# A change to a kernel

A Trainium2 kernel in Tile for eight cores. Each change is traced through the code before it is run; then its result is given, and at the end why.

## The inputs

From the reference program:

~~~python
D_MODEL = 1024
BATCH = 1
SEQ = 512
DEPTH = 1
DEC_BATCH = 1
DEC_SEQ = 1024
PAST_LEN = 128
HEAD_DIM = 64
ATTN_HEADS = 8
ATTN_WIDTH = ATTN_HEADS * HEAD_DIM
DILATION_PATTERNS = ((128, 1), (512, 4), (2048, 16))
ATTN_BLOCK = 64
ROPE_THETA = 10000.0
GLA_HEADS = 4
GLA_DK = 64
GLA_DV = 128
GLA_KW = GLA_HEADS * GLA_DK
GLA_VW = GLA_HEADS * GLA_DV
GLA_GATE_RANK = 16
GLA_TAU = 16.0
GLA_CHUNK = 64
MIX_WIDTH = ATTN_WIDTH + GLA_VW
D_FF = -(-8 * D_MODEL // (3 * 256)) * 256
EPS = 1e-6
MASK_VALUE = -1e30
SPLIT_SIZES = (ATTN_WIDTH, ATTN_WIDTH, ATTN_WIDTH, GLA_KW, GLA_KW, GLA_VW, GLA_VW, GLA_GATE_RANK, GLA_GATE_RANK)
IN_COLS = sum(SPLIT_SIZES)
kernel_name = "hybrid_dilated_attn_gla_encoder"
_drawn_inputs = setup_float32
def setup_float32(seed: int = 0) -> dict:
    key = jax.random.key(0)
    ks = jax.random.split(key, 16)
    f32 = jnp.float32
    nrm = lambda k, shape, scale: jax.random.normal(k, shape, f32) * scale
    return {
        "x_prompt": nrm(ks[0], (BATCH, SEQ, D_MODEL), 1.0),
        "x_sample": nrm(ks[1], (DEC_BATCH, DEC_SEQ, D_MODEL), 1.0),
        "norm1_g": 1.0 + nrm(ks[2], (DEPTH, D_MODEL), 0.02),
        "w_in": nrm(ks[3], (DEPTH, D_MODEL, IN_COLS), D_MODEL ** -0.5),
        "gate_up_fwd": nrm(ks[4], (DEPTH, GLA_GATE_RANK, GLA_KW), GLA_GATE_RANK ** -0.5),
        "gate_bias_fwd": nrm(ks[5], (DEPTH, GLA_KW), 0.1),
        "gate_up_bwd": nrm(ks[6], (DEPTH, GLA_GATE_RANK, GLA_KW), GLA_GATE_RANK ** -0.5),
        "gate_bias_bwd": nrm(ks[7], (DEPTH, GLA_KW), 0.1),
        "gla_norm_g": 1.0 + nrm(ks[8], (DEPTH, GLA_VW), 0.02),
        "w_out": nrm(ks[9], (DEPTH, MIX_WIDTH, D_MODEL), MIX_WIDTH ** -0.5),
        "norm2_g": 1.0 + nrm(ks[10], (DEPTH, D_MODEL), 0.02),
        "w_gate": nrm(ks[11], (DEPTH, D_MODEL, D_FF), D_MODEL ** -0.5),
        "w_up": nrm(ks[12], (DEPTH, D_MODEL, D_FF), D_MODEL ** -0.5),
        "w_down": nrm(ks[13], (DEPTH, D_FF, D_MODEL), D_FF ** -0.5),
        "final_norm_g": 1.0 + nrm(ks[14], (D_MODEL,), 0.02),
    }
def setup_float32(seed=0):
    import zlib
    import numpy as np
    out = dict(_drawn_inputs(seed))
    spreads = {}
    factors = {'norm1_g': 3.055,
     'gate_bias_fwd': 3.949,
     'gate_bias_bwd': 4.168,
     'gla_norm_g': 6.898,
     'norm2_g': 4.208,
     'final_norm_g': 2.873}
    for name, (base, spread) in spreads.items():
        noise = np.random.default_rng([zlib.crc32(name.encode()), seed]).standard_normal(out[name].shape)
        drawn = base * np.exp(spread * noise) if base else spread * noise
        out[name] = jnp.asarray(drawn.astype(out[name].dtype))
    for name, factor in factors.items():
        out[name] = (out[name] * factor).astype(out[name].dtype)
    return out
def setup_inputs():
    return {k: jnp.asarray(v).astype(jnp.bfloat16) for k, v in setup_float32(0).items()}
~~~

## The kernel

This version passes the check below. Parts that the changes do not touch are left out, as marked.

~~~python
import numpy as np
import concourse.bass as bass
from concourse import mybir
from concourse.libnrt import (TRN2_NUM_CORES_PER_NODE, PhysicalAddress, get_dma_mask_from_physical,
                              logical_to_physical_core_id)
BF = mybir.dt.bfloat16
F32 = mybir.dt.float32
AF = mybir.ActivationFunctionType
OP = mybir.AluOpType
AX = mybir.AxisListType
EPS = 1e-6
NEG = -1e30
# ... lines 13 to 16 left out
    dst = logical_to_physical_core_id(arm.logical - rank, arm.node_id_4, trn_type="TRN2")
# ... lines 18 to 20 left out
    base = arm.logical - arm.logical % 8
# ... lines 22 to 28 left out
    rot = np.zeros((128, 128), np.float32)
    for base in (0, 64):
# ... lines 31 to 34 left out
    b1 = np.where(np.abs(w - s) <= 64, 0.0, NEG)
    b4 = np.zeros((2, 128, 256))
# ... lines 37 to 40 left out
        b4[h] = np.where(m == 0, NEG, np.log(np.maximum(m, 1)))
    b4 = b4.transpose(1, 0, 2).reshape(128, 512)
# ... lines 43 to 52 left out
    rope = []
# ... lines 54 to 59 left out
def kernel(tc, ins, outs):
# ... lines 61 to 69 left out
    grp = [list(range(8))]
    from contextlib import ExitStack
    es = ExitStack()
    with es:
        wt = es.enter_context(tc.sbuf_pool(name="wt", bufs=1))
        ps = es.enter_context(tc.psum_pool(name="ps", bufs=2))
        bp = es.enter_context(tc.sbuf_pool(name="bp", bufs=1))
        def bank(tag):
            return ps.tile([128, 512], F32, tag=tag, name=tag)
# ... lines 79 to 81 left out
        sendQ = at_([64, 8, 576], BF, W0, "sendQ")
        sendGV = at_([128, 8, 576], BF, W0 + 9216, "sendGV")
        wout = at_([128, 8, 1024], BF, W0, "wout")
# ... lines 85 to 89 left out
        off = X0
        for n, wd, c0 in (("q", 512, 0), ("k", 512, 512), ("v", 512, 1024), ("vg", 512, 2048), ("og", 512, 2560),
                          ("qg", 256, 1536), ("kg", 256, 1792)):
# ... lines 93 to 97 left out
        og = at_([128, 4, 192], F32, X0 + 45056, "og")
        osq = at_([128, 4, 192], BF, X0 + 48128, "osq")
        qT = at_([128, 1536], BF, D0, "qT")
        kT = at_([128, 1536], BF, D0 + 3072, "kT")
        vaT = at_([64, 1536], BF, D0 + 6144, "vaT")
        Vn = at_([128, 12, 128], BF, D0 + 9216, "Vn")
        Vc = at_([128, 12, 128], BF, D0 + 12288, "Vc")
        recvQ = at_([64, 8, 576], BF, D0 + 15360, "recvQ")
        st = at_([128, 16, 128], BF, G0 + 34816, "st")
        stT = at_([128, 4, 128], F32, G0 + 38912, "stT")
        sendG = at_([128, 8, 192], BF, G0 + 40960, "sendG")
# ... lines 109 to 114 left out
        kn = at_([128, 8, 128], BF, D0 + 33792, "kn")
        vgn = at_([128, 8, 128], BF, D0 + 35840, "vgn")
        knp = at_([64, 8, 128], BF, D0 + 37888, "knp")
        vgp = at_([64, 8, 128], BF, D0 + 39936, "vgp")
        wdn = [at_([128, 2, 1024], BF, D0 + 4096 * k, f"wdn{k}") for k in range(11)]
        csa = bp.tile([128, 256], BF, name="csa")
        csb = bp.tile([128, 896], BF, name="csb")
        ident, rot = csa[:, 0:128], csa[:, 128:256]
        b1, b4, fold = csb[:, 0:256], csb[:, 256:768], csb[:, 768:896]
        tri = bp.tile([128, 192], BF, name="tri")
        rope = bp.tile([128, 2, 192], BF, name="rope")
        gr = bp.tile([28, 128], BF, name="gr")
        gv = bp.tile([128, 28], F32, name="gv")
        g1, g2, gfin, gg = gv[:, 0:8], gv[:, 8:16], gv[:, 16:24], gv[:, 24:28]
        xo0 = bp.tile([128, 1024], BF, name="xo0")
        xo1 = bp.tile([64, 1024], BF, name="xo1")
        xnT = bp.tile([128, 8, 192], BF, name="xnT")
        smask = bp.tile([128, 4, 192], BF, name="smask")
        ones = bp.tile([128, 128], BF, name="ones")
        mhalf = bp.tile([128, 1], F32, name="mhalf")
        epst = bp.tile([128, 1], F32, name="epst")
        wr32 = bp.tile([128, 8, 32], BF, name="wr32")
        rT = bp.tile([65, 192], BF, name="rT")
        upz = bp.tile([65, 4, 192], BF, name="upz")
        sendD = bp.tile([128, 8, 2], F32, name="sendD")
        recvD = bp.tile([128, 8, 2], F32, name="recvD")
        sog = bp.tile([128, 4, 192], BF, name="sog")
        recvA = bp.tile([64, 8, 192], BF, name="recvA")
        recvG = bp.tile([128, 8, 192], BF, name="recvG")
        sendA = at_([64, 8, 192], BF, D0 + 41984, "sendA")
        rg = bp.tile([128, 4, 192], F32, name="rg")
        osg = bp.tile([128, 4, 192], BF, name="osg")
        mixG = bp.tile([128, 4, 192], BF, name="mixG")
# ... lines 148 to 151 left out
        nc.sync.dma_start(xo1[32:64, :], xp[bass.ds(480 - pid * 32, 32), :])
        nc.sync.dma_start(csa[:], t_const[:, 0:256])
        nc.sync.dma_start(gr[0:8, :], ins["norm1_g"][0].rearrange("(k p) -> k p", p=128))
        def load_wi(n, i):
            t, c = wi[n, i]
            return nc.sync.dma_start(t[:], w_in[:, :, c:c + 256])
        def after(dma, behind):
            tc.add_manual_dep(dma.ins, behind.ins.name, mybir.DependencyInfo(mybir.DependencyClass.Sync, mybir.DependencyReason.DATA),
                              reason="load behind the exchange")
        nc.vector.memset(ones[:], 1.0)
        nc.vector.memset(mhalf[:], -0.5)
        nc.vector.memset(epst[:], EPS)
        nc.vector.memset(upz[:], 0.0)
        nc.vector.memset(wr[:], 0.0)
        nc.vector.memset(rT[64:65, :], 1.0)
        nc.sync.dma_start(wr32[:], w_in[:, :, 3072:3104])
        load_wi("q", 0)
        for i, d in enumerate(("fwd", "bwd")):
            nc.sync.dma_start(upz[32 * i:32 * i + 16, :, 64 * i:64 * i + 64],
                              ins["gate_up_" + d][0].rearrange("r (h k) -> r h k", h=4))
            nc.sync.dma_start(upz[64:65, :, 64 * i:64 * i + 64], ins["gate_bias_" + d][0:1].rearrange("o (h k) -> o h k", h=4))
        load_wi("q", 1)
        nc.vector.tensor_copy(upz[:, :, 128:192], upz[:, :, 0:64])
        nc.sync.dma_start(rope[:].rearrange("p a t -> p (a t)"), t_rope[bass.ds(pid, 1)].rearrange("o p c -> p (o c)"))
        for n, i in (("vg", 0), ("vg", 1), ("qg", 0), ("kg", 0), ("k", 0), ("k", 1), ("v", 0), ("v", 1)):
# ... lines 177 to 179 left out
        for i, (n, k) in enumerate((("norm2_g", 8), ("final_norm_g", 8), ("gla_norm_g", 4))):
            v = ins[n] if n == "final_norm_g" else ins[n][0]
            nc.sync.dma_start(gr[8 * i + 8:8 * i + 8 + k, :], v.rearrange("(k p) -> k p", p=128))
        load_wi("og", 0)
        load_wi("og", 1)
        def load_gu(name, c):
            dst = (wg if name == "w_gate" else wu)[c]
            src = ins[name][0].rearrange("(k p) c -> p k c", p=128)
            for k in range(0, 8, 4):
                yield nc.sync.dma_start(dst[:, k:k + 4, :], src[:, k:k + 4, gcol[c]:gcol[c] + GW[c]])
        with tc.sbuf_pool(name="rot", bufs=2) as rp:
# ... lines 191 to 195 left out
            for i, (dg, n) in enumerate(((dg0, 128), (dg1, 64))):
                rs = rr[0:n, 2 + i:3 + i]
# ... lines 198 to 216 left out
            pg_ = ps.tile([128, 1024], BF, tag="tr", name="pg_")
# ... lines 218 to 235 left out
            def proj(n, i, tag="mm"):
                p = bank(tag)
                for e in range(2):
                    for k in range(8):
                        nc.tensor.matmul(p[:, e * 192:(e + 1) * 192], lhsT=wi[n, i][0][:, k, e * 128:(e + 1) * 128],
                                         rhs=xnT[:, k, :], start=k == 0, stop=k == 7)
                return p[:, 0:384].rearrange("p (e t) -> p e t", e=2)
# ... lines 243 to 249 left out
            for hp in range(2):
                hs = slice(2 * hp, 2 * hp + 2)
                pz = bank("s")
                for e in range(2):
                    for u, o, wd in ((0, 0, 128), (64, 128, 64)):
                        nc.tensor.matmul(pz[:, e * 192 + o:e * 192 + o + wd], lhsT=upz[:, hp * 2 + e, u:u + 128], rhs=rT[:, o:o + wd],
                                         start=True, stop=True)
                zv = pz[:, 0:384].rearrange("p (e t) -> p e t", e=2)
                nc.scalar.activation(la[:, hs, :], zv, AF.Abs)
                nc.vector.tensor_scalar(zm[:, hs, :], zv, 0.0, None, op0=OP.min)
                nc.scalar.activation(la[:, hs, :], la[:, hs, :], AF.Exp, scale=-1.0)
                nc.scalar.activation(la[:, hs, :], la[:, hs, :], AF.Ln, bias=1.0)
                nc.vector.tensor_tensor(la[:, hs, :], la[:, hs, :], zm[:, hs, :], op=OP.subtract)
                nc.vector.tensor_tensor_scan(cum[:, hs, :].rearrange("p h t -> p (h t)"), smask[:, hs, :].rearrange("p h t -> p (h t)"),
                                             la[:, hs, :].rearrange("p h t -> p (h t)"), 0.0, op0=OP.mult, op1=OP.add)
                nc.scalar.activation(ep[:, hs, :], cum[:, hs, :], AF.Exp, scale=-1.0 / 16)
                nc.scalar.activation(en[:, hs, :], cum[:, hs, :], AF.Exp, scale=1.0 / 16)
            for d in range(2):
# ... lines 268 to 295 stand in the diff
                nc.scalar.activation(sendGV[:, 4 * jp:4 * jp + 4:2, 384:576], pv, AF.Copy)
# ... lines 297 to 303 stand in the diff
                    for half, d, tok, o, wd in ((0, 0, slice(0, 128), 0, 128), (1, 0, slice(128, 192), 128, 64),
                                                (1, 1, REV[0][0], 0, 128), (0, 1, REV[1][0], 128, 64)):
# ... lines 306 to 311 stand in the diff
                cc.wait_inc(cc.sems[0], i0, acquire=[recvD[:]])
# ... lines 313 to 362 stand in the diff
                                     start=i == 0, stop=i == 3, skip_group_check=True)
# ... lines 364 to 439 stand in the diff
                    nc.tensor.transpose(pv[:, i * 64:(i + 1) * 64], vaT[:, t0 + i * 128:t0 + (i + 1) * 128], ident[0:64, 0:64])
                for r in range(4):
# ... lines 442 to 461 stand in the diff
                nc.vector.tensor_tensor(og[:, js, 128:192], recvG[:, 4 * jp:4 * jp + 4:2, 128:192], recvG[:, 4 * jp + 1:4 * jp + 4:2, 191:127:-1],
                                        op=OP.add)
                nc.scalar.activation(osq[:, js, :], og[:, js, :], AF.Square)
                p = bank("tr")
                nc.tensor.matmul(p[:, 0:384], lhsT=ones[:], rhs=osq[:, js, :], start=True, stop=True)
                rgv = rg[:, js, :]
                nc.scalar.activation(rgv, p[:, 0:384].rearrange("p (e t) -> p e t", e=2), AF.Ln, bias=epst[:], scale=1.0 / 128)
                nc.scalar.activation(rgv, rgv, AF.Exp, scale=-0.5)
                nc.gpsimd.tensor_tensor(osg[:, js, :], og[:, js, :], sog[:, js, :], op=OP.mult)
                nc.vector.tensor_tensor(mixG[:, js, :], osg[:, js, :], rg[:, js, :], op=OP.mult)
        with tc.sbuf_pool(name="sb", bufs=1) as sb, tc.sbuf_pool(name="sr", bufs=3) as sr:
            mixA = sb.tile([128, 4, 192], BF, name="mixA")
            nc.vector.tensor_copy(mixA[0:64], recvA[:, 0:8:2, :])
            nc.vector.tensor_copy(mixA[64:128], recvA[:, 1:8:2, :])
# ... lines 476 to 479 left out
            pss = bank("o")
            for mp in range(4):
                p = bank("mm" if mp % 2 == 0 else "s")
                for e in range(2):
                    m = mp * 2 + e
                    c = e * 192
                    nc.tensor.matmul(p[:, c:c + 128], lhsT=xo0[:, m * 128:(m + 1) * 128], rhs=ident, start=e == 0, stop=False,
                                     skip_group_check=True)
# ... lines 488 to 493 left out
                pv = p[:, 0:384].rearrange("p (e t) -> p e t", e=2)
# ... lines 495 to 538 left out
            with tc.collective(replica_groups=grp, shared_outs=[t[:] for t in gat], sems=3) as cc:
                for i in range(3):
# ... lines 541 to 546 left out
                    for k in range(22):
                        for n in range(2):
                            nc.tensor.matmul(y[64 * n:64 * n + 64, :], lhsT=act[:, k, tk], rhs=wdn[k // 2][:, k % 2, n * 512:(n + 1) * 512],
                                             start=False, stop=k == 21, skip_group_check=True)
                    nc.scalar.activation(jk[:], y[:], AF.Square, accum_out=ss[:, i:i + 1])
                    nc.vector.tensor_tensor(yg[i][:], y[:], gfp[:], op=OP.mult)
                    pf = bank("mm")
                    nc.tensor.matmul(pf[:, 0:1], lhsT=foldf[:], rhs=ss[:, i:i + 1], start=True, stop=True)
                    rv = ss[:, 4 + i:5 + i]
                    nc.vector.tensor_scalar(rv, pf[:, 0:1], 1.0 / 1024, EPS, op0=OP.mult, op1=OP.add)
                    nc.gpsimd.tensor_tensor(rv, rv, mhalf[:], op=OP.pow)
                    nc.vector.tensor_scalar(f[i][:], yg[i][:], rv, None, op0=OP.mult)
                    for arm in tc.SwitchCoreId([mybir.EngineType.Pool], n=2 * TRN2_NUM_CORES_PER_NODE):
                        rank, pa, mask = _route(arm)
                        cc.remote_dma(gat[i][:, rank, :], f[i][:], remote_sem=cc.sems[i], pid=pa.pnc, routing_id=pa.rid, dma_engine_mask=mask)
                        if rank == 0:
                            cc.wait_inc(cc.sems[i], _arrivals(arm), acquire=[gat[i][:]])
                    with tc.If(pid == 0):
                        for n in range(2):
                            ns = slice(512 * n, 512 * n + 512)
                            g = gat[i]
                            if i == 0:
                                nc.sync.dma_start(dsts[0][:, :, ns], g[64 * n:64 * n + 64])
                            elif i == 1:
                                nc.sync.dma_start(dsts[1][:, :, ns], g[64 * n:64 * n + 64, ::-1, :])
# ... lines 572 to 676 stand in the diff
~~~

## The check

Each version is built for the chip and then run in the instruction-level simulator with its race detector on. The run must end, and the outputs must be finite and agree with the reference within bounds. A version can fail by a data race, a semaphore race, a deadlock, NaN or inf, wrong values, a read of memory that it has not written, or a refusal by the build. The simulator fills memory that was never written with NaN and refuses most reads of bytes that still belong to an earlier tile. Tile gives a tile its slot at its first write; tiles of one tag take their slots in the order in which the code first writes them, while other ready work may be reordered; a deadlock over slots is found when the kernel is built.

## Change 1, to the kernel above

~~~diff
--- before.py
+++ after.py
@@ -268,28 +268,28 @@
                 rows = slice(64 * d, 64 * d + 64)
                 nc.vector.tensor_copy(sendD[rows, d:8:2, :], ep[rows, :, 63:128:64])
                 nc.vector.tensor_copy(sendD[rows, 1 - d:8:2, :], ep[rows, :, 159:192:32])
-            def attn_proj(n, col):
-                for jp in range(2):
-                    pv = proj(n, jp)
-                    if n != "v":
-                        qr = rp.tile([128, 384], BF, tag="qr", name="qr")
-                        qc = rp.tile([128, 384], BF, tag="qc", name="qc")
-                        qs = rp.tile([128, 384], BF, tag="qs", name="qs")
-                        nc.scalar.activation(qr[:].rearrange("p (e t) -> p e t", e=2), pv, AF.Copy)
-                        for dst, a in ((qc, 0), (qs, 1)):
-                            nc.vector.tensor_tensor(dst[:].rearrange("p (e t) -> p e t", e=2), qr[:].rearrange("p (e t) -> p e t", e=2),
-                                                    rope[:, a, :].unsqueeze(1).to_broadcast([128, 2, 192]), op=OP.mult)
-                        pr = bank("o")
-                        nc.tensor.matmul(pr[:, 0:384], lhsT=ident, rhs=qc[:], start=True, stop=False)
-                        nc.tensor.matmul(pr[:, 0:384], lhsT=rot, rhs=qs[:], start=False, stop=True)
-                        pv = pr[:, 0:384].rearrange("p (e t) -> p e t", e=2)
-                    for hh in range(2):
-                        dst = sendQ[:, 4 * jp + hh:4 * jp + hh + 3:2, col:col + 192]
-                        if n == "v" and hh:
-                            nc.vector.tensor_copy(dst, pv[64:128])
-                        else:
-                            nc.scalar.activation(dst, pv[64 * hh:64 * hh + 64], AF.Copy, scale=0.125 if n == "q" else 1.0)
-            attn_proj("q", 0)
+            t3 = lambda t: t[:].rearrange("p (e t) -> p e t", e=2)
+            def rope_mul(pv):
+                qr = rp.tile([128, 384], BF, tag="qr", name="qr")
+                cs = [rp.tile([128, 384], BF, tag=f"q{a}", name=f"q{a}") for a in range(2)]
+                nc.scalar.activation(t3(qr), pv, AF.Copy)
+                for a in range(2):
+                    nc.vector.tensor_tensor(t3(cs[a]), t3(qr), rope[:, a, :].unsqueeze(1).to_broadcast([128, 2, 192]), op=OP.mult)
+                return cs
+            def rope_add(cs):
+                pr = bank("o")
+                nc.tensor.matmul(pr[:, 0:384], lhsT=ident, rhs=cs[0][:], start=True, stop=False)
+                nc.tensor.matmul(pr[:, 0:384], lhsT=rot, rhs=cs[1][:], start=False, stop=True)
+                return pr[:, 0:384].rearrange("p (e t) -> p e t", e=2)
+            def to_sendQ(pv, jp, col, scale, eng=0):
+                for hh in range(2):
+                    dst = sendQ[:, 4 * jp + hh:4 * jp + hh + 3:2, col:col + 192]
+                    if eng and hh:
+                        nc.vector.tensor_copy(dst, pv[64:128])
+                    else:
+                        nc.scalar.activation(dst, pv[64 * hh:64 * hh + 64], AF.Copy, scale=scale)
+            for jp in range(2):
+                to_sendQ(rope_add(rope_mul(proj("q", jp))), jp, 0, 0.125)
             REV = ((slice(127, None, -1), 0, 128), (slice(191, 127, -1), 128, 64))
             for jp in range(2):
                 pv = proj("vg", jp)
@@ -297,7 +297,7 @@
                 for rv, o, wd in REV:
                     nc.scalar.activation(sendGV[:, 4 * jp + 1:4 * jp + 4:2, 384 + o:384 + o + wd], pv[:, :, rv], AF.Copy)
             for n, col, ee in (("qg", 0, ep), ("kg", 192, en)):
-                pv = proj(n, 0)
+                pv = proj(n, 0, "mm" if n == "qg" else "s")
                 for hh in range(2):
                     src = pv[64 * hh:64 * hh + 64]
                     sc = 0.125 if n == "qg" else 1.0
@@ -306,6 +306,9 @@
                         hs = slice(64 * half, 64 * half + 64)
                         nc.vector.scalar_tensor_tensor(sendGV[hs, 2 * hh + d:8:4, col + o:col + o + wd], src[:, :, tok], sc,
                                                        ee[hs, hh::2, o:o + wd], op0=OP.mult, op1=OP.mult)
+            region = es.enter_context(ExitStack())
+            region.enter_context(tc.manual_schedule(engines={mybir.EngineType.PE, mybir.EngineType.Activation, mybir.EngineType.DVE,
+                                                             mybir.EngineType.Pool}))
             with tc.collective(replica_groups=grp, shared_outs=[recvGV[:], recvD[:]], sems=2) as cc:
                 i0 = cc.remote_dma_broadcast_einops(recvD[:], sendD[:], remote_sem=cc.sems[0], rearrange="R p S f -> S p R f")
                 i1 = cc.remote_dma_broadcast_einops(recvGV[:], sendGV[:], remote_sem=cc.sems[1], rearrange="R p S f -> S p R f")
@@ -313,50 +316,36 @@
                 cc.wait_inc(cc.sems[1], i1, acquire=[recvGV[:]])
             for d_ in load_gu("w_gate", 0):
                 after(d_, cc.last_trigger)
-            attn_proj("k", 192)
-            attn_proj("v", 384)
+            c0 = rope_mul(proj("k", 0, "mm"))
+            c1 = rope_mul(proj("k", 1, "s"))
+            to_sendQ(rope_add(c0), 0, 192, 1.0)
+            v0 = proj("v", 0)
+            to_sendQ(rope_add(c1), 1, 192, 1.0)
+            to_sendQ(v0, 0, 384, 1.0, 1)
+            to_sendQ(proj("v", 1), 1, 384, 1.0, 1)
             with tc.collective(replica_groups=grp, shared_outs=[recvQ[:]], sems=1) as cc:
                 iq = cc.remote_dma_broadcast_einops(recvQ[:], sendQ[:], remote_sem=cc.sems[0], rearrange="R p S f -> S p R f")
                 cc.wait_inc(cc.sems[0], iq, acquire=[recvQ[:]])
-            for jp in range(2):
-                nc.scalar.activation(rg[:, 2 * jp:2 * jp + 2, :], proj("og", jp), AF.Copy)
-            stream = list(load_gu("w_gate", 1))
-            for d_ in stream:
-                after(d_, cc.last_trigger)
-            wo_src = ins["w_out"][0].rearrange("(k p) c -> p k c", p=128)
-            for k in range(0, 8, 4):
-                stream.append(nc.sync.dma_start(wout[:, k:k + 4, :], wo_src[:, k:k + 4, :]))
-                after(stream[-1], stream[-3])
-            for name, c in (("w_up", 0), ("w_up", 1), ("w_gate", 2), ("w_up", 2), ("w_up", 3)):
-                for d_ in load_gu(name, c):
-                    stream.append(d_)
-                    after(stream[-1], stream[-3])
             Q = lambda r, a, b: recvGV[:, r, a:b]
-            for dst, dstp, col, eng in ((kn, knp, 192, 0), (vgn, vgp, 384, 1)):
-                pk = ps.tile([128, 1024], BF, tag="tr", name="pk")
+            for dst, n, col, tag in ((knp, 64, 320, "tr"), (kn, 128, 192, "tr"), (vgp, 64, 512, "s"), (vgn, 128, 384, "s")):
+                pk = ps.tile([128, 1024], BF, tag=tag, name="pk")
                 for r in range(8):
-                    nc.tensor.transpose(pk[0:64, r * 128:(r + 1) * 128], Q(r, col + 128, col + 192), ident)
-                if eng:
-                    nc.scalar.activation(dstp[:], pk[0:64, :].rearrange("p (r c) -> p r c", r=8), AF.Copy)
+                    nc.tensor.transpose(pk[0:n, r * 128:(r + 1) * 128], Q(r, col, col + n), ident)
+                pkv = pk[0:n, :].rearrange("p (r c) -> p r c", r=8)
+                if tag == "s":
+                    nc.scalar.activation(dst[:], pkv, AF.Copy)
                 else:
-                    nc.vector.tensor_copy(dstp[:], pk[0:64, :].rearrange("p (r c) -> p r c", r=8))
-                pk = ps.tile([128, 1024], BF, tag="tr", name="pk")
-                for r in range(8):
-                    nc.tensor.transpose(pk[:, r * 128:(r + 1) * 128], Q(r, col, col + 128), ident)
-                if eng:
-                    nc.scalar.activation(dst[:], pk[:].rearrange("p (r c) -> p r c", r=8), AF.Copy)
-                else:
-                    nc.vector.tensor_copy(dst[:], pk[:].rearrange("p (r c) -> p r c", r=8))
+                    nc.vector.tensor_copy(dst[:], pkv)
             atp = rp.tile([64, 8, 64], BF, tag="atp", name="atp", bufs=1)
             at = rp.tile([128, 8, 128], BF, tag="at", name="at", bufs=1)
-            pa = bank("tr")
+            pa = bank("o")
             for r in range(8):
                 nc.tensor.matmul(pa[0:64, r * 64:(r + 1) * 64], lhsT=Q(r, 320, 384), rhs=Q(r, 128, 192),
                                  start=r == 0, stop=r == 7, skip_group_check=True)
             nc.vector.tensor_tensor(atp[:], pa[0:64, :].rearrange("p (r c) -> p r c", r=8),
                                     tri[0:64, 128:192].unsqueeze(1).to_broadcast([64, 8, 64]), op=OP.mult)
             for hf in range(2):
-                pa = bank("tr")
+                pa = bank("o")
                 for i in range(4):
                     r = 4 * hf + i
                     nc.tensor.matmul(pa[:, i * 128:(i + 1) * 128], lhsT=Q(r, 192, 320), rhs=Q(r, 0, 128),
@@ -364,76 +353,58 @@
                 nc.vector.tensor_tensor(at[:, 4 * hf:4 * hf + 4, :], pa[:].rearrange("p (r c) -> p r c", r=4),
                                         tri[:, 0:128].unsqueeze(1).to_broadcast([128, 4, 128]), op=OP.mult)
             place = lambda n: (n, 0) if n < 8 else (15 - n, 1)
-            for n in range(15):
-                if n % 4 == 0:
-                    pkv = bank("tr")
-                    for i in range(min(4, 15 - n)):
-                        r, par = place(n + i)
-                        for kk, vv, wd in ((kn, vgn, 64), (knp, vgp, 32)):
-                            nc.tensor.matmul(pkv[:, i * 128:(i + 1) * 128], lhsT=kk[par * wd:par * wd + wd, r, :],
-                                             rhs=vv[par * wd:par * wd + wd, r, :], start=i == 0 and wd == 64,
-                                             stop=(i == 3 or n + i == 14) and wd == 32, skip_group_check=True)
-                cur, kvv = stT[:, n % 4, :], pkv[:, (n % 4) * 128:(n % 4 + 1) * 128]
+            kvb = {}
+            def kv(g):
+                kvb[g] = bank("tr")
+                m = min(4, 15 - 4 * g)
+                for i in range(m):
+                    r, par = place(4 * g + i)
+                    for kk, vv, wd in ((kn, vgn, 64), (knp, vgp, 32)):
+                        nc.tensor.matmul(kvb[g][:, i * 128:(i + 1) * 128], lhsT=kk[par * wd:par * wd + wd, r, :],
+                                         rhs=vv[par * wd:par * wd + wd, r, :], start=i == 0 and wd == 64, stop=i == m - 1 and wd == 32,
+                                         skip_group_check=True)
+            def chain(n):
+                cur, kvv = stT[:, n % 4, :], kvb[n // 4][:, (n % 4) * 128:(n % 4 + 1) * 128]
                 if n == 0:
                     nc.vector.tensor_copy(cur, kvv)
                 else:
                     r, par = place(n - 1)
                     nc.vector.scalar_tensor_tensor(cur, stT[:, (n - 1) % 4, :], recvD[:, r, par:par + 1], kvv, op0=OP.mult, op1=OP.add)
                 r, par = place(n)
-                nc.scalar.activation(st[:, n + 1, :], cur, AF.Copy, scale=recvD[:, r, par:par + 1])
-            po = bank("tr")
-            for r in range(8):
-                nc.tensor.matmul(po[:, r * 64:(r + 1) * 64], lhsT=vgp[:, r, :], rhs=atp[:, r, :],
-                                 start=r == 0, stop=False, skip_group_check=True)
-            for n in range(1, 16):
-                r, par = (n, 0) if n < 8 else (15 - n, 1)
-                nc.tensor.matmul(po[:, r * 64 + 32 * par:r * 64 + 32 * par + 32], lhsT=st[:, n, :],
-                                 rhs=Q(r, 128 + 32 * par, 160 + 32 * par), start=False, stop=n == 15, skip_group_check=True)
-            nc.scalar.activation(sendG[:, :, 128:192], po[:].rearrange("p (r t) -> p r t", r=8), AF.Copy)
-            poa, pob = bank("mm"), bank("mm")
-            for r in range(8):
-                po = poa if r < 4 else pob
-                nc.tensor.matmul(po[:, (r % 4) * 128:(r % 4 + 1) * 128], lhsT=vgn[:, r, :], rhs=at[:, r, :],
-                                 start=r % 4 == 0, stop=False, skip_group_check=True)
-            for n in range(1, 16):
-                r, par = (n, 0) if n < 8 else (15 - n, 1)
-                po = poa if r < 4 else pob
-                c = (r % 4) * 128 + 64 * par
-                nc.tensor.matmul(po[:, c:c + 64], lhsT=st[:, n, :], rhs=Q(r, 64 * par, 64 * par + 64),
-                                 start=False, stop=n in (11, 15), skip_group_check=True)
-            for hf, po in ((1, pob), (0, poa)):
-                nc.scalar.activation(sendG[:, 4 * hf:4 * hf + 4, 0:128], po[:].rearrange("p (r t) -> p r t", r=4), AF.Copy)
-            with tc.collective(replica_groups=grp, shared_outs=[recvG[:]], sems=1) as cc:
-                ig = cc.remote_dma_broadcast_einops(recvG[:], sendG[:], remote_sem=cc.sems[0], rearrange="R p S f -> S p R f")
-                cc.wait_inc(cc.sems[0], ig, acquire=[recvG[:]])
-            pg2 = ps.tile([128, 1024], BF, tag="tr", name="pg2")
-            nc.tensor.transpose(pg2[:, 0:28], gr[:], ident[0:28, 0:28])
-            nc.vector.tensor_copy(gv[:, 8:28], pg2[:, 8:28])
+                if n < 4:
+                    nc.scalar.activation(st[:, n + 1, :], cur, AF.Copy, scale=recvD[:, r, par:par + 1])
+                else:
+                    nc.gpsimd.tensor_scalar(st[:, n + 1, :], cur, recvD[:, r, par:par + 1], None, op0=OP.mult)
+            kv(0)
             for jp in range(2):
-                pv = rg[:, 2 * jp:2 * jp + 2, :]
-                sge = rp.tile([128, 384], F32, tag="row", name="sge")
-                sgm = rp.tile([128, 384], F32, tag="sgm", name="sgm", bufs=1)
-                sgev, sgmv = (t[:].rearrange("p (e t) -> p e t", e=2) for t in (sge, sgm))
-                nc.scalar.activation(sgev, pv, AF.Abs)
-                nc.scalar.activation(sge[:], sge[:], AF.Exp, scale=-1.0)
-                nc.scalar.activation(sge[:], sge[:], AF.Ln, bias=1.0)
-                nc.vector.scalar_tensor_tensor(sgmv, pv, 0.0, sgev, op0=OP.min, op1=OP.subtract)
-                nc.scalar.activation(sgm[:], sgm[:], AF.Exp)
-                for e in range(2):
-                    j = jp * 2 + e
-                    nc.vector.scalar_tensor_tensor(sog[:, j, :], pv[:, e, :], gg[:, j:j + 1], sgmv[:, e, :], op0=OP.mult, op1=OP.mult)
-            for eng, dst, col in ((nc.vector, qT, 0), (nc.scalar, kT, 192), (nc.scalar, vaT, 384)):
+                nc.scalar.activation(rg[:, 2 * jp:2 * jp + 2, :], proj("og", jp), AF.Copy)
+            chain(0)
+            chain(1)
+            chain(2)
+            osig = rp.tile([128, 4, 192], F32, tag="osig", name="osig", bufs=1)
+            nc.scalar.activation(osig[:], rg[:], AF.Exp, scale=-1.0)
+            cpv = nc.vector.tensor_copy
+            cpa = lambda a, b: nc.scalar.activation(a, b, AF.Copy)
+            first = None
+            for cp, dst, col in ((cpv, qT, 0), (cpa, kT, 192), (nc.gpsimd.tensor_copy, vaT, 384)):
                 for base, o, wd in ((0, 128, 32), (512, 0, 64)):
                     n = 8 * wd
-                    cp = eng.tensor_copy if eng is nc.vector else (lambda a, b: nc.scalar.activation(a, b, AF.Copy))
-                    cp(dst[0:64, base:base + n].rearrange("p (r t) -> p r t", r=8), recvQ[:, :, col + o:col + o + wd])
+                    ins_ = cp(dst[0:64, base:base + n].rearrange("p (r t) -> p r t", r=8), recvQ[:, :, col + o:col + o + wd])
+                    first = first or ins_
                     cp(dst[0:64, base + n:base + 2 * n].rearrange("p (r t) -> p r t", r=8), recvQ[:, ::-1, col + o + wd:col + o + 2 * wd])
-            post = []
-            for off, S in ((0, 512), (512, 1024)):
-                p1, p2 = attention(nc, bank, rp, off, S, qT, kT, Vn, Vc, ident, b1, b4, sendA)
-                post.append(p2)
-                p1()
-            for g in range(3):
+            stream = []
+            for name, c in (("w_gate", 1), ("w_out", 0), ("w_up", 0), ("w_up", 1), ("w_gate", 2), ("w_up", 2), ("w_up", 3)):
+                if name == "w_out":
+                    wo_src = ins["w_out"][0].rearrange("(k p) c -> p k c", p=128)
+                    loads = (nc.sync.dma_start(wout[:, k:k + 4, :], wo_src[:, k:k + 4, :]) for k in range(0, 8, 4))
+                else:
+                    loads = load_gu(name, c)
+                for d_ in loads:
+                    stream.append(d_)
+                    after(d_, stream[-3] if len(stream) > 2 else first)
+            P = Attn(nc, ps, bank, rp, 0, 512, qT, kT, Vn, Vc, ident, b1, b4, sendA)
+            S = Attn(nc, ps, bank, rp, 512, 1024, qT, kT, Vn, Vc, ident, b1, b4, sendA)
+            def vtr(g):
                 t0 = g * 512
                 pv = ps.tile([128, 1024], BF, tag="tr", name="pv")
                 for i in range(4):
@@ -442,20 +413,101 @@
                     nc.tensor.transpose(pv[:, 256 + r * 64:256 + (r + 1) * 64], vaT[:, t0 + r:t0 + 512:4], ident[0:64, 0:64])
                 nc.scalar.activation(Vn[:, 4 * g:4 * g + 4, 0:64], pv[:, 0:256].rearrange("p (i c) -> p i c", i=4), AF.Copy)
                 nc.scalar.activation(Vc[:, 4 * g:4 * g + 4, 0:64], pv[:, 256:512].rearrange("p (i c) -> p i c", i=4), AF.Copy)
-            for p2 in post:
-                p2()
+            P.score1(0)
+            chain(3)
+            kv(1)
+            P.score1(1)
+            chain(4)
+            P.score1(2)
+            chain(5)
+            S.score1(0)
+            vtr(0)
+            P.rows(0, "mm")
+            chain(6)
+            S.score1(1)
+            chain(7)
+            kv(2)
+            S.score1(2)
+            P.rowmin(0)
+            vtr(1)
+            P.score2(0, "mm")
+            chain(8)
+            S.score1(3)
+            P.score2(1, "mm")
+            chain(9)
+            S.score1(4)
+            P.pv(0)
+            P.score2(2, "mm")
+            chain(10)
+            S.score1(5)
+            P.pv(1)
+            vtr(2)
+            chain(11)
+            kv(3)
+            S.score1(6)
+            P.pv(2)
+            chain(12)
+            S.score1(7)
+            P.sums(0)
+            chain(13)
+            S.rows(0, "mm")
+            S.rows(1, "s")
+            P.finish(0)
+            chain(14)
+            S.rowmin(0)
+            S.rowmin(1)
+            po = bank("tr")
+            for r in range(8):
+                nc.tensor.matmul(po[:, r * 64:(r + 1) * 64], lhsT=vgp[:, r, :], rhs=atp[:, r, :],
+                                 start=r == 0, stop=False, skip_group_check=True)
+            for n in range(1, 16):
+                r, par = place(n)
+                nc.tensor.matmul(po[:, r * 64 + 32 * par:r * 64 + 32 * par + 32], lhsT=st[:, n, :], rhs=Q(r, 128 + 32 * par, 160 + 32 * par),
+                                 start=False, stop=n == 15, skip_group_check=True)
+            S.score2(0, "s")
+            S.score2(1, "s")
+            po2 = [bank("mm"), bank("mm")]
+            for hf in (1, 0):
+                for r in range(4 * hf, 4 * hf + 4):
+                    nc.tensor.matmul(po2[hf][:, (r % 4) * 128:(r % 4 + 1) * 128], lhsT=vgn[:, r, :], rhs=at[:, r, :],
+                                     start=r % 4 == 0, stop=False, skip_group_check=True)
+                for n in (range(4, 12) if hf else (1, 2, 3, 12, 13, 14, 15)):
+                    r, par = place(n)
+                    c = (r % 4) * 128 + 64 * par
+                    nc.tensor.matmul(po2[hf][:, c:c + 64], lhsT=st[:, n, :], rhs=Q(r, 64 * par, 64 * par + 64),
+                                     start=False, stop=n in (11, 15), skip_group_check=True)
+                nc.scalar.activation(sendG[:, 4 * hf:4 * hf + 4, 0:128], po2[hf][:].rearrange("p (r t) -> p r t", r=4), AF.Copy)
+            nc.vector.tensor_copy(sendG[:, :, 128:192], po[:].rearrange("p (r t) -> p r t", r=8))
+            with tc.collective(replica_groups=grp, shared_outs=[recvG[:]], sems=1) as cc:
+                ig = cc.remote_dma_broadcast_einops(recvG[:], sendG[:], remote_sem=cc.sems[0], rearrange="R p S f -> S p R f")
+                pg2 = ps.tile([128, 1024], BF, tag="tr", name="pg2")
+                nc.tensor.transpose(pg2[:, 0:28], gr[:], ident[0:28, 0:28])
+                nc.vector.tensor_copy(gv[:, 8:28], pg2[:, 8:28])
+                nc.gpsimd.tensor_scalar(osig[:], osig[:], 1.0, None, op0=OP.add)
+                nc.gpsimd.tensor_tensor(osig[:], rg[:], osig[:], op=OP.divide)
+                nc.gpsimd.tensor_tensor(sog[:], osig[:], gg.unsqueeze(2).to_broadcast([128, 4, 192]), op=OP.mult)
+                cc.wait_inc(cc.sems[0], ig, acquire=[recvG[:]])
+            for j in range(2, 8):
+                S.pv(j - 2)
+                S.score2(j, "s")
+            S.pv(6)
+            S.pv(7)
+            for c in range(2):
+                S.sums(c)
+                S.finish(c)
+            with tc.collective(replica_groups=grp, shared_outs=[recvA[:]], sems=1) as cc:
+                ia = cc.remote_dma_broadcast_einops(recvA[:], sendA[:], remote_sem=cc.sems[0], rearrange="R p S f -> S p R f")
+                cc.wait_inc(cc.sems[0], ia, acquire=[recvA[:]])
+            region.close()
+            for d_ in load_gu("w_gate", 3):
+                stream.append(d_)
+                after(d_, stream[-3])
+            wd_src = ins["w_down"][0].rearrange("(k p) c -> p k c", p=128)
+            for k in range(11):
+                stream.append(nc.sync.dma_start(wdn[k][:], wd_src[:, 2 * k:2 * k + 2, :]))
             pw = bank("o")
             for j in range(8):
                 nc.tensor.matmul(pw[:, 0:384], lhsT=ones[0:64, :], rhs=sendA[:, 0:2, :], start=True, stop=True)
-            with tc.collective(replica_groups=grp, shared_outs=[recvA[:]], sems=1) as cc:
-                ia = cc.remote_dma_broadcast_einops(recvA[:], sendA[:], remote_sem=cc.sems[0], rearrange="R p S f -> S p R f")
-                cc.wait_inc(cc.sems[0], ia, acquire=[recvA[:]])
-            for d_ in load_gu("w_gate", 3):
-                stream.append(d_)
-                after(stream[-1], stream[-3])
-            wd_src = ins["w_down"][0].rearrange("(k p) c -> p k c", p=128)
-            for k in range(11):
-                stream.append(nc.sync.dma_start(wdn[k][:], wd_src[:, 2 * k:2 * k + 2, :]))
             for jp in range(2):
                 js = slice(jp * 2, jp * 2 + 2)
                 nc.vector.tensor_tensor(og[:, js, 0:128], recvG[:, 4 * jp:4 * jp + 4:2, 0:128], recvG[:, 4 * jp + 1:4 * jp + 4:2, 127::-1], op=OP.add)
@@ -572,105 +624,109 @@
                             else:
                                 nc.sync.dma_start(dsts[2][:, :, ns], g[64 * n:64 * n + 32])
                                 nc.sync.dma_start(dsts[3][:, :, ns], g[64 * n + 32:64 * n + 64, ::-1, :])
-def attention(nc, bank, rp, off, S, qT, kT, Vn, Vc, ident, b1, b4, sendA):
-    T = S // 128
-    H = S // 512
-    t0 = off // 128
-    def window(i):
-        lo, hi = max(0, 128 * i - 64), min(S, 128 * i + 192)
+class Attn:
+    def __init__(self, nc, ps, bank, rp, off, S, qT, kT, Vn, Vc, ident, b1, b4, sendA):
+        self.nc, self.bank, self.rp, self.off, self.S = nc, bank, rp, off, S
+        self.T, self.H, self.t0 = S // 128, S // 512, off // 128
+        self.qT, self.kT, self.Vn, self.Vc, self.ident, self.b1, self.b4, self.sendA = qT, kT, Vn, Vc, ident, b1, b4, sendA
+        self.nm = rp.tile([128, 16], BF, tag=f"nm{off}", name="nm", bufs=1)
+        self.row, self.pb, self.PT, self.O, self.rs = {}, {}, {}, {}, {}
+    def window(self, i):
+        lo, hi = max(0, 128 * i - 64), min(self.S, 128 * i + 192)
         return lo, hi, lo - (128 * i - 64)
-    def scores(st, mv):
-        for pair in range(T // 2):
-            p = bank("s")
-            nc.tensor.matmul(p[:], lhsT=ident, rhs=b1.unsqueeze(1).to_broadcast([128, 2, 256]), start=True, stop=False,
-                             skip_group_check=True)
-            cells = []
+    def scores(self, j, st, mv, tag):
+        nc, off, S = self.nc, self.off, self.S
+        p = self.bank(tag)
+        mm = lambda out, a, b, start, stop: nc.tensor.matmul(out, lhsT=a, rhs=b, start=start, stop=stop, skip_group_check=True)
+        if j < self.T // 2:
+            mm(p[:], self.ident, self.b1.unsqueeze(1).to_broadcast([128, 2, 256]), True, False)
             for e in range(2):
-                i = pair * 2 + e
-                lo, hi, c0 = window(i)
-                nc.tensor.matmul(p[:, 256 * e + c0:256 * e + c0 + hi - lo], lhsT=st[:, off + 128 * i:off + 128 * (i + 1)],
-                                 rhs=mv[:, off + lo:off + hi], start=False, stop=e == 1, skip_group_check=True)
-                cells.append((i, 256 * e + c0, lo, hi))
-            yield 0, pair, p, cells
-        if H == 1:
-            p = bank("s")
-            nc.tensor.matmul(p[:], lhsT=ident, rhs=b4[:, 0:128].unsqueeze(1).to_broadcast([128, 4, 128]), start=True, stop=False,
-                             skip_group_check=True)
+                i = j * 2 + e
+                lo, hi, c0 = self.window(i)
+                mm(p[:, 256 * e + c0:256 * e + c0 + hi - lo], st[:, off + 128 * i:off + 128 * (i + 1)], mv[:, off + lo:off + hi],
+                   False, e == 1)
+        elif self.H == 1:
+            mm(p[:], self.ident, self.b4[:, 0:128].unsqueeze(1).to_broadcast([128, 4, 128]), True, False)
             for r in range(4):
-                nc.tensor.matmul(p[:, 128 * r:128 * (r + 1)], lhsT=st[:, off + r:off + S:4], rhs=mv[:, off + r:off + S:4],
-                                 start=False, stop=r == 3, skip_group_check=True)
-            yield 1, 0, p, None
+                mm(p[:, 128 * r:128 * (r + 1)], st[:, off + r:off + S:4], mv[:, off + r:off + S:4], False, r == 3)
         else:
-            for r in range(4):
-                p = bank("s")
-                nc.tensor.matmul(p[:], lhsT=ident, rhs=b4, start=True, stop=False, skip_group_check=True)
-                for h in range(2):
-                    nc.tensor.matmul(p[:, 256 * h:256 * (h + 1)], lhsT=st[:, off + 512 * h + r:off + 512 * (h + 1):4],
-                                     rhs=mv[:, off + r:off + S:4], start=False, stop=h == 1, skip_group_check=True)
-                yield 2, r, p, None
-    p1 = lambda: _pass1(nc, bank, rp, off, S, T, H, qT, kT, ident, scores)
-    p2 = lambda: _pass2(nc, bank, rp, off, S, T, H, t0, qT, kT, Vn, Vc, scores, sendA)
-    return p1, p2
-def _pass1(nc, bank, rp, off, S, T, H, qT, kT, ident, scores):
-    nm = rp.tile([128, 16], BF, tag="nm", name="nm")
-    for kind, idx, p, cells in scores(qT, kT):
-        if kind == 0:
-            i0 = idx * 2
-            if i0 == 0 or i0 + 2 == T:
-                for i, c, lo, hi in cells:
-                    nc.vector.tensor_reduce(nm[:, i:i + 1], p[:, c:c + hi - lo], AX.X, OP.max, negate=True)
+            r = j - self.T // 2
+            mm(p[:], self.ident, self.b4, True, False)
+            for h in range(2):
+                mm(p[:, 256 * h:256 * (h + 1)], st[:, off + 512 * h + r:off + 512 * (h + 1):4], mv[:, off + r:off + S:4], False, h == 1)
+        return p
+    def score1(self, j):
+        nc, T, nm = self.nc, self.T, self.nm
+        p = self.scores(j, self.qT, self.kT, "s")
+        red = lambda out, src: nc.vector.tensor_reduce(out, src, AX.X, OP.max, negate=True)
+        if j < T // 2:
+            if j in (0, T // 2 - 1):
+                for e in range(2):
+                    lo, hi, c0 = self.window(2 * j + e)
+                    red(nm[:, 2 * j + e:2 * j + e + 1], p[:, 256 * e + c0:256 * e + c0 + hi - lo])
             else:
-                nc.vector.tensor_reduce(nm[:, i0:i0 + 2], p[:].rearrange("p (e w) -> p e w", e=2), AX.X, OP.max, negate=True)
-        elif kind == 1:
-            nc.vector.tensor_reduce(nm[:, T:T + 4], p[:].rearrange("p (e w) -> p e w", e=4), AX.X, OP.max, negate=True)
+                red(nm[:, 2 * j:2 * j + 2], p[:].rearrange("p (e w) -> p e w", e=2))
+        elif self.H == 1:
+            red(nm[:, T:T + 4], p[:].rearrange("p (e w) -> p e w", e=4))
         else:
-            nc.vector.tensor_reduce(nm[:, T + 2 * idx:T + 2 * idx + 2], p[:].rearrange("p (e w) -> p e w", e=2), AX.X, OP.max,
-                                    negate=True)
-    for c in range(H):
-        pa, pb = bank("s"), bank("s")
+            r = j - T // 2
+            red(nm[:, T + 2 * r:T + 2 * r + 2], p[:].rearrange("p (e w) -> p e w", e=2))
+    def rows(self, c, tag):
+        nc, T, nm, ident = self.nc, self.T, self.nm, self.ident
+        pa, pb = self.bank(tag), self.bank(tag)
         for e in range(4):
             nc.tensor.matmul(pa[64:65, 128 * e:128 * (e + 1)], lhsT=nm[:, 4 * c + e:4 * c + e + 1], rhs=ident,
                              start=e == 0, stop=e == 3, skip_group_check=True)
         for r in range(4):
-            col = T + (r if H == 1 else 2 * r + c)
+            col = T + (r if self.H == 1 else 2 * r + c)
             nc.tensor.matmul(pb[64:65, r:512:4], lhsT=nm[:, col:col + 1], rhs=ident, start=r == 0, stop=r == 3, skip_group_check=True)
-        row = rp.tile([65, 512], F32, tag="row", name="row")
-        nc.scalar.activation(row[64:65, :], pa[64:65, :], mybir.ActivationFunctionType.Copy)
-        nc.vector.tensor_tensor(qT[64:65, off + 512 * c:off + 512 * (c + 1)], row[64:65, :], pb[64:65, :], op=OP.min)
-def _pass2(nc, bank, rp, off, S, T, H, t0, qT, kT, Vn, Vc, scores, sendA):
-    O = [bank("o") for _ in range(H)]
-    begun = [False] * H
-    def pv(c, out_sl, lhsT, rhs):
-        nc.tensor.matmul(O[c][:, out_sl], lhsT=lhsT, rhs=rhs, start=not begun[c], stop=False, skip_group_check=True)
-        begun[c] = True
-    for kind, idx, p, cells in scores(kT, qT):
-        PT = rp.tile([128, 512], BF, tag="PT", name="PT", bufs=3)
-        nc.scalar.activation(PT[:], p[:], mybir.ActivationFunctionType.Exp)
-        if kind == 0:
-            for i, col, lo, hi in cells:
+        row = self.rp.tile([65, 512], F32, tag="row", name="row")
+        nc.scalar.activation(row[64:65, :], pa[64:65, :], AF.Copy)
+        self.row[c], self.pb[c] = row, pb
+    def rowmin(self, c):
+        off = self.off
+        self.nc.vector.tensor_tensor(self.qT[64:65, off + 512 * c:off + 512 * (c + 1)], self.row[c][64:65, :], self.pb[c][64:65, :],
+                                     op=OP.min)
+    def score2(self, j, tag):
+        p = self.scores(j, self.kT, self.qT, tag)
+        self.PT[j] = self.rp.tile([128, 512], BF, tag="PT", name="PT", bufs=3)
+        self.nc.scalar.activation(self.PT[j][:], p[:], AF.Exp)
+    def pv(self, j):
+        H, T, t0 = self.H, self.T, self.t0
+        if not self.O:
+            self.O = {c: self.bank("o") for c in range(H)}
+            self.begun = [False] * H
+        PT = self.PT[j]
+        def mm(c, out_sl, lhsT, rhs):
+            self.nc.tensor.matmul(self.O[c][:, out_sl], lhsT=lhsT, rhs=rhs, start=not self.begun[c], stop=False, skip_group_check=True)
+            self.begun[c] = True
+        if j < T // 2:
+            for e in range(2):
+                i = 2 * j + e
+                lo, hi, c0 = self.window(i)
+                col = 256 * e + c0
                 for c in range(H):
                     a, b = max(lo, 512 * c), min(hi, 512 * (c + 1))
                     if a < b:
-                        pv(c, slice(a - 512 * c, b - 512 * c), Vn[:, t0 + i, :], PT[:, col + a - lo:col + b - lo])
-        elif kind == 1:
+                        mm(c, slice(a - 512 * c, b - 512 * c), self.Vn[:, t0 + i, :], PT[:, col + a - lo:col + b - lo])
+        elif H == 1:
             for r in range(4):
-                pv(0, slice(r, 512, 4), Vc[:, t0 + r, :], PT[:, 128 * r:128 * (r + 1)])
+                mm(0, slice(r, 512, 4), self.Vc[:, t0 + r, :], PT[:, 128 * r:128 * (r + 1)])
         else:
+            r = j - T // 2
             for h in range(2):
                 for c in range(2):
-                    pv(c, slice(idx, 512, 4), Vc[:, t0 + 4 * h + idx, :], PT[:, 256 * h + 128 * c:256 * h + 128 * (c + 1)])
-    for c in range(H):
-        rs_ = rp.tile([65, 512], F32, tag="row", name="rsum")
-        rs = rs_[0:64, :]
-        nc.scalar.activation(rs, O[c][64:128, :], mybir.ActivationFunctionType.Ln)
-        nc.scalar.activation(rs, rs, mybir.ActivationFunctionType.Exp, scale=-1.0)
-        if H == 1:
-            ov, rv = (t.rearrange("p (b t) -> p b t", t=32) for t in (O[c][0:64, :], rs))
-            nc.vector.tensor_tensor(sendA[:, :, 128:160], ov[:, 0:8], rv[:, 0:8], op=OP.mult)
-            nc.vector.tensor_tensor(sendA[:, :, 160:192], ov[:, 15:7:-1], rv[:, 15:7:-1], op=OP.mult)
+                    mm(c, slice(r, 512, 4), self.Vc[:, t0 + 4 * h + r, :], PT[:, 256 * h + 128 * c:256 * h + 128 * (c + 1)])
+    def sums(self, c):
+        t = self.rp.tile([65, 512], F32, tag="row", name="rsum")
+        self.rs[c] = t[0:64, :]
+        self.nc.scalar.activation(self.rs[c], self.O[c][64:128, :], AF.Copy)
+    def finish(self, c):
+        wd = 32 if self.H == 1 else 64
+        ov, rv = (t.rearrange("p (b t) -> p b t", t=wd) for t in (self.O[c][0:64, :], self.rs[c]))
+        if self.H == 1:
+            parts = ((128, slice(0, 8)), (160, slice(15, 7, -1)))
         else:
-            ov, rv = (t.rearrange("p (b t) -> p b t", t=64) for t in (O[c][0:64, :], rs))
-            if c == 0:
-                nc.vector.tensor_tensor(sendA[:, :, 0:64], ov, rv, op=OP.mult)
-            else:
-                nc.vector.tensor_tensor(sendA[:, :, 64:128], ov[:, ::-1], rv[:, ::-1], op=OP.mult)
+            parts = ((64 * c, slice(None, None, -1) if c else slice(None)),)
+        for o, b in parts:
+            self.nc.vector.tensor_tensor(self.sendA[:, :, o:o + wd], ov[:, b], rv[:, b], op=OP.divide)
~~~

### Trace

1. Hunks in order.
- Hunk 1: `attn_proj` becomes `rope_mul`, `rope_add`, `to_sendQ`; tags `qr`, `q0`, `q1`, bank "o".
- Hunk 2: the "kg" projection takes bank "s".
- Hunk 3: `tc.manual_schedule` opens over PE, Activation, DVE and Pool.
- Hunk 4: k/v projections interleaved; transposes of `recvGV` on "tr" and "s"; `pa` on "o".
- Hunk 5: `kv`/`chain` split, Pool scaling of `st`, `osig`, load stream moved later, `vtr`.
- Hunk 6: a hand-ordered sequence on all four bank tags; `recvG` and `recvA` exchanges; `pw` now follows the `wdn` loads.
- Hunk 7: `attention` becomes class `Attn`; `nm` has a tag per instance; Ln/Exp becomes divide.

2. Projections. `c0 = rope_mul(proj("k", 0, "mm"))` and `c1 = rope_mul(proj("k", 1, "s"))` keep two sets of `qr/q0/q1` alive, with bufs=2. The two `rope_add` calls use "o" and are read by ACT copies. On "mm" the order is k0, v0, v1, og0, og1. k0 is freed by its `qr` copy and v0 by `to_sendQ(v0, ...)`, which stands before `proj("v", 1)`. Columns 0, 192 and 384 of `sendQ` are all written before its send.

3. Transposes. Old columns were `col + 128` for the 64-row parts: 320 and 512. The new tuples give `knp` 320, `kn` 192, `vgp` 512, `vgn` 384, with n matching. A `[128, 1024]` BF tile is 2048 bytes, one bank. All four destinations are filled before `kv(0)` or `po`.

4. "tr" slots. Order: knp, kn, kv0, kv1, vtr0, kv2, vtr1, vtr2, kv3, po, pg2. `kv(1)` follows `chain(3)`, the last read of kv0. vtr0 runs with kv1 alive, so two slots suffice. `kv(2)` follows `chain(7)`. vtr2 comes before `chain(11)` with kv2 alive; vtr1 has already been copied out by ACT. Even if vtr2 had to wait for kv2, `chain(11)` on DVE needs from PE only kv2, which PE wrote long before. `po` follows `chain(14)`; pg2 can take the slot of kv3. No cycle.

5. "mm" and "s" slots. `P.rows(0, "mm")` takes two banks; ACT reads `pa`, and `P.rowmin(0)` reads `pb` before `P.score2(0, "mm")`. The three P scores are each freed by their Exp. `S.rows(0, "mm")` takes two, freed by the ACT copy and `S.rowmin(0)`, both before `po2`. On "s", `S.rows(1, "s")` follows `S.score1(7)`, whose reduce frees it; `S.rowmin(1)` precedes `S.score2(0, "s")`. These close.

6. "o" slots. Two `pr`, three `pa`, then P's one bank, then S's two. S first writes O in `S.pv(0)`, after `P.finish(0)`. `S.pv(0)` touches c=0 only (i=0,1, hi at most 320); `S.pv(1)` has i=3 with hi 576, so it starts c=1 with `begun` False. Closes.

7. Tag "row", pool bufs=2. P's `rsum` is written in `P.sums(0)`, S's first row in `S.rows(0, "mm")`, the second in `S.rows(1, "s")`, and only then comes `P.finish(0)`, the last read of `rsum`. Three tiles are wanted with two slots. Does ACT block for ever? The third copy waits for `P.finish(0)`. That is a DVE instruction behind `chain(13)`; it needs `O[0]` and `rsum`, both produced earlier. The DVE instructions ahead of it do not need the third row: `S.rowmin(1)` stands after `finish` and `chain(14)`. PE's matmuls for the row banks also do not wait for it. With order fixed per engine, the wait resolves; only a single global order would stick, and the call names a set of engines.

8. PT, bufs=3. P: 0, 1, pv0, 2, pv1, pv2. S: 0 and 1, then `S.pv(j - 2)` before `S.score2(j, "s")`. At most two or three are alive. Closes.

9. Who writes Vn, Vc and qT row 64? `vtr(0)` fills indices 0–3 before `P.pv(0)`; `vtr(1)` and `vtr(2)` fill 4–11 before `S.pv(0)`. `P.rowmin(0)` writes columns 0:512 after P's three first-pass scores; S's eight first-pass scores precede `S.rowmin(0)`. `nm` columns: P reads 0–7, S 0–15; the reductions cover exactly those. The initial contents of rows 64–127 are set in lines left out and are not changed.

10. State arithmetic. `place(n)` gives r=n or 15−n. For hf=1, n runs 4–11, r in 4–7, stop at 11; for hf=0, n=1–3 and 12–15, r in 0–3, stop at 15. `stT` reuse at n%4 is an ordinary tracked overwrite. Pool's `tensor_scalar` reads `stT` and `recvD`, both SBUF. The Trainium skill's PSUM page denies GpSimd any PSUM access; the `vaT` copies, `osig` and `sog` operands are SBUF too, so none breaks that.

11. Gate. `osig = exp(-rg)`, then +1, then `rg / osig`, times `gg`. This equals rg·sigmoid(rg)·gg as before. With gate values of standard deviation near 3, exp stays far from overflow. `gg` is written by the DVE copy `gv[:, 8:28]`, placed before the Pool multiply. `finish` divides O by sums copied to partitions 0–63: one PSUM input, as the PSUM page requires for VectorE. Reversals and offsets 128, 160, 0, 64 match the old code.

12. Exchanges. If Pool runs the waits, its order is send D and GV, wait, send Q, wait, `vaT`, chain scalings, send G, gate work, wait G, send A, wait A. Each core sends before it waits, and nothing that feeds a send needs a later receipt. All eight `sendG` blocks are written (0:128 by ACT, 128:192 by DVE) before the send.

13. `pw` reads `sendA[:, 0:2, :]` after the `wdn` loads. `sendA` starts at D0+41984; `wdn[10]` spans D0+40960 to 45056, so it covers those bytes. Earlier, `pw` stood before the loads. Is the read a race or refused? The body of `at_` is left out. The code relies on overlaps being ordered (`wout` over `sendQ`, `wdn` over `kn`), so either the read is ordered behind the load or the load behind the read. Neither makes a cycle, since no load needs `pw` through another path. `pw` is not read in the printed lines, and either content is finite. A refusal would need the read to be ordered behind the load.

14. Loads. `after(d_, stream[-3] if len(stream) > 2 else first)` chains each load two back, starting at the first `qT` copy; `w_gate` 3 and `wdn` remain behind the attention reads in program order.

15. Space. `osig` adds 3072 bytes and `sgm` gives back 1536; `nm` is unchanged in total. Growth is about 1.5 KiB, and the whole cannot be formed.

16. Weighing. The riskiest accesses are the `sendA` read after `wdn[10]` (G or B if overlaps are not tracked as assumed) and the three-deep "row" tag (D if the order were global). The second closes on `P.finish(0)` being independent DVE work; the first on the unused, finite `pw` and the overlap ordering. The forecast is a pass, with that overlap as the main doubt.

Verdict before the run: it passes the check (chance of passing: 69 in 100).

### Result

The version was refused by the build.

~~~text
AssertionError: tensor_tensor on nc.gpsimd: divide with in0 dt.float32, in1 dt.float32 and out dt.float32 has no Pool-engine datapath: with a floating-point out the Pool engine runs only pow, or add, subtract and mult on floating-point inputs (neuron-cc: NCC_IBIR766 "the Pool engine only supports pow/add/subtract/mult for float TensorTensor", or NCC_IXCG966 / NCC_IXCG083 when in0 is a 32- or 64-bit integer); use nc.vector.tensor_tensor
~~~

## Trying a fix

The message says that a `tensor_tensor` on `nc.gpsimd` asks for divide with `in0`, `in1` and `out` all float32, and that with a floating-point out the Pool engine runs only pow, add, subtract and mult. The change wrote `nc.gpsimd.tensor_tensor(osig[:], rg[:], osig[:], op=OP.divide)`; `rg` and `osig` are both F32, so that is the line. Its neighbours on Pool are an add and a mult, and the chain scalings and the older `mhalf` line use mult and pow. The only other divide, in `finish`, is already on `nc.vector`. A repair has to supply rg / (1 + exp(-rg)) from an engine that divides. Moving the one line to VectorE keeps the new gate formula, the in-place buffer and the hand-written order, and needs no constant tile for a pow.

~~~diff
--- before.py
+++ after.py
@@ -485,5 +485,5 @@
                 nc.vector.tensor_copy(gv[:, 8:28], pg2[:, 8:28])
                 nc.gpsimd.tensor_scalar(osig[:], osig[:], 1.0, None, op0=OP.add)
-                nc.gpsimd.tensor_tensor(osig[:], rg[:], osig[:], op=OP.divide)
+                nc.vector.tensor_tensor(osig[:], rg[:], osig[:], op=OP.divide)
                 nc.gpsimd.tensor_tensor(sog[:], osig[:], gg.unsqueeze(2).to_broadcast([128, 4, 192]), op=OP.mult)
                 cc.wait_inc(cc.sems[0], ig, acquire=[recvG[:]])
~~~

The divide leaves Pool for the engine that the message names. On DVE it follows the copy into `gv` and waits only for the Pool add; Pool's multiply then waits for it. The Pool work ahead of that add needs `sendG`, whose DVE copy stands earlier, so no cycle forms. No space is added. The main risks are faults that the refusal hid: the slots of tag "row", the pool total with `osig`, and the late `pw` read of `sendA`. A pass is likelier than not. Chance of passing: 70 in 100.

The patched version stopped with an error in the simulator.

~~~text
concourse.bass_interp.WorkerFailure: Worker process crashed during simulation: 1 (exit code 1), 2 (exit code 1), 3 (exit code 1), 4 (exit code 1), 5 (exit code 1), 6 (exit code 1), 7 (exit code 1), 8 (exit code 1)
Worker 1 raised NotImplementedError: DVE TensorTensor wait:S[Activation_88]>=59 out=[dt.bfloat16@sendA_187_set+128:[[1536, 64], [192, 8], [1, 32]]] in=[dt.float32@o_932_set:[[512, 64], [1, 256]], dt.float32@rsum_988_set:[[512, 64], [1, 256]]] op=AluOpType.divide  layer=timed_kernel: divide has no VectorE implementation on trn2 (neuron-cc rejects it); use GpSimd
(The other workers' errors are in this exception's `raised`, and on stderr.)
~~~

### A second try, on top of the first

The run shows that the first try removed Pool's refusal and let the build finish, but fell short: it moved the divide to an engine that has none. The new message says that divide has no VectorE implementation on trn2. The instruction it prints writes `sendA` at +128 in 8 blocks of 32, from `o_932_set` and `rsum_988_set`. That is `P.finish(0)`, whose line the change wrote with `op=OP.divide`; the moved gate line has the same fault. The printed advice to use GpSimd cannot hold here: `O` lies in PSUM, and the first message denies Pool a float divide. Both places need a reciprocal and a mult. The Trainium skill's ScalarE page names VectorE's reciprocal for this. In `finish` it acts on the SBUF sums; in the gate on `osig`.

~~~diff
--- before.py
+++ after.py
@@ -485,5 +485,6 @@
                 nc.vector.tensor_copy(gv[:, 8:28], pg2[:, 8:28])
                 nc.gpsimd.tensor_scalar(osig[:], osig[:], 1.0, None, op0=OP.add)
-                nc.vector.tensor_tensor(osig[:], rg[:], osig[:], op=OP.divide)
+                nc.vector.reciprocal(osig[:], osig[:])
+                nc.gpsimd.tensor_tensor(osig[:], rg[:], osig[:], op=OP.mult)
                 nc.gpsimd.tensor_tensor(sog[:], osig[:], gg.unsqueeze(2).to_broadcast([128, 4, 192]), op=OP.mult)
                 cc.wait_inc(cc.sems[0], ig, acquire=[recvG[:]])
@@ -724,4 +725,5 @@
     def finish(self, c):
         wd = 32 if self.H == 1 else 64
+        self.nc.vector.reciprocal(self.rs[c], self.rs[c])
         ov, rv = (t.rearrange("p (b t) -> p b t", t=wd) for t in (self.O[c][0:64, :], self.rs[c]))
         if self.H == 1:
@@ -730,3 +732,3 @@
             parts = ((64 * c, slice(None, None, -1) if c else slice(None)),)
         for o, b in parts:
-            self.nc.vector.tensor_tensor(self.sendA[:, :, o:o + wd], ov[:, b], rv[:, b], op=OP.divide)
+            self.nc.vector.tensor_tensor(self.sendA[:, :, o:o + wd], ov[:, b], rv[:, b], op=OP.mult)
~~~

No printed line asks for divide any more, and each reciprocal stands once before its products, in place, with a tracked wait between them. `finish` stays the last use of `rsum`, so tag "row" closes as before, and the finished build has already settled space and slots. The remaining risk is in what the simulator has not reached: the late `pw` read of `sendA`, a race in the exchanges, or wrong values. A pass is likelier. Chance of passing: 77 in 100.

The patched version passed the check.

The pass confirms the reciprocal and mult at both places, and that slots, space and the late `pw` read hold; it was not run on a chip. The patch cures both faults. It gives up the single-op divide: `finish` gains a VectorE instruction, and the gate gains a step between Pool and VectorE. No printed divide remains. The first try said that a repair has to supply the quotient "from an engine that divides". That was false: a reciprocal and a mult give it without any divide. VectorE's reciprocal is not the only source either: Pool's pow could serve the gate, and `finish` could take back ACT's Ln and Exp. Neither place was tested alone.

## Why change 1 failed

Two engine rules decide the case, and both come from the messages, not from a skill page. With a floating-point output, a Pool `tensor_tensor` has only pow, add, subtract and mult. A VectorE `tensor_tensor` has no divide on trn2. The patch therefore builds each quotient from a reciprocal and a product. For the divide in `finish` Pool was no way out, since `O` is in PSUM. The first message's advice to use `nc.vector` led straight into the second rule: the build stopped at the Pool line, and the simulator then reached the divide in `finish`.

The kernel before the change kept clear of both rules. It formed the gate with ACT Abs, Exp, Ln and Exp and with `nc.vector.scalar_tensor_tensor`. It normalised attention with ACT Ln, then Exp with `scale=-1.0`, and a VectorE mult. Slots, semaphores and values play no part in either stop.

On a chip. The build refuses this version, so no program exists and nothing reaches a chip.

The trace in hindsight. What step 10 states of memory holds, but it tested the Pool work for nothing else: "`osig` and `sog` operands are SBUF too, so none breaks that". Step 11 tested the algebra of the gate, "then `rg / osig`", and for `finish` the memory of the operands, "one PSUM input, as the PSUM page requires for VectorE". Neither asked whether the engine has divide. The engine, the op and the dtypes were all printed at both places. The older Pool line with `OP.pow` and the ones with `OP.mult` give no support for divide; the first even takes a reciprocal root by pow.

Step 16 was false: it named the `sendA` read and the "row" tag as the riskiest accesses and forecast a pass, while neither divide was among its doubts.

Step 12 reasoned under the condition "If Pool runs the waits", and that condition does not hold here. By default `cc.wait_inc` executes nothing and holds no engine; this core's later accesses to the acquired buffers wait.

The patched version keeps the `pw` read of `sendA` after the `wdn[10]` load in program order, and the three "row" tiles of step 7, and it passed. Step 13 left the direction of the first open. For tiles placed by offset that overlap, the first write of the later tile waits for the last use of the earlier one, so the load stands behind the read. Step 7 closed the second rightly.

To carry over. When arithmetic moves to another engine or takes another op, check the op together with its dtypes as well as the memory of its operands: a floating-point `tensor_tensor` on Pool takes pow, add, subtract and mult, and one on VectorE has no divide on trn2 either. After a refusal, look for the same op on the other engines too.
